# A change to a kernel

A Trainium2 kernel in Tile. Each change is traced through the code before it is run; then its result is given, and at the end why.

## The inputs

From the reference program:

~~~python
D_MODEL = 1024
BATCH = 1
SEQ = 512
DEPTH = 1
RET_HEADS = 4
RET_DK = 128
RET_DV = 128
RET_CHUNK = 128
ROPE_BASE = 10000.0
ATT_Q_HEADS = 8
ATT_KV_HEADS = 2
ATT_GROUP = ATT_Q_HEADS // ATT_KV_HEADS
ATT_HEAD_DIM = 64
WINDOW = 128
ATT_BLOCK = 128
NUM_BUCKETS = 32
MAX_DISTANCE = 128
N_EXPERTS = 32
TOP_K = 4
D_FF = D_MODEL
SWIGLU_ALPHA = 1.702
SWIGLU_LIMIT = 7.0
MOE_BLOCK = 128
PLE_DIM = 256
EPS = 1e-5
RET_WIDTH = RET_HEADS * RET_DV
ATT_WIDTH = ATT_Q_HEADS * ATT_HEAD_DIM
MIX_WIDTH = RET_WIDTH + ATT_WIDTH
IN_SIZES = (RET_HEADS * RET_DK, RET_HEADS * RET_DK, RET_HEADS * RET_DV, RET_WIDTH,
            ATT_Q_HEADS * ATT_HEAD_DIM, ATT_KV_HEADS * ATT_HEAD_DIM, ATT_KV_HEADS * ATT_HEAD_DIM)
IN_WIDTH = sum(IN_SIZES)
kernel_name = "hymba_retention_swa_sinks_moe_ple"
_drawn_inputs = setup_inputs
def setup_inputs(seed: int = 0) -> dict:
    key = jax.random.key(seed)
    ks = jax.random.split(key, 24)
    def nrm(k, shape, scale):
        return jax.random.normal(k, shape, jnp.float32) * scale
    return {
        "x": nrm(ks[0], (BATCH, SEQ, D_MODEL), 1.0),
        "p": nrm(ks[1], (DEPTH, BATCH, SEQ, PLE_DIM), 1.0),
        "positions": (jnp.arange(SEQ, dtype=jnp.int32)[None, :]
                      + jax.random.randint(ks[2], (BATCH, 1), 0, 1024, jnp.int32)),
        "rel_bias_table": nrm(ks[3], (NUM_BUCKETS, ATT_Q_HEADS), 0.5),
        "g_mix_norm": 1.0 + nrm(ks[4], (DEPTH, D_MODEL), 0.01),
        "w_in": nrm(ks[5], (DEPTH, D_MODEL, IN_WIDTH), D_MODEL ** -0.5),
        "b_in": nrm(ks[6], (DEPTH, IN_WIDTH), 0.01),
        "ret_norm_g": 1.0 + nrm(ks[7], (DEPTH, RET_HEADS, RET_DV), 0.01),
        "att_sinks": nrm(ks[8], (DEPTH, ATT_Q_HEADS), 0.5),
        "w_out": nrm(ks[9], (DEPTH, MIX_WIDTH, D_MODEL), MIX_WIDTH ** -0.5),
        "g_moe_norm": 1.0 + nrm(ks[10], (DEPTH, D_MODEL), 0.01),
        "w_router": nrm(ks[11], (DEPTH, D_MODEL, N_EXPERTS), D_MODEL ** -0.5),
        "b_router": nrm(ks[12], (DEPTH, N_EXPERTS), 0.01),
        "w_up": nrm(ks[13], (DEPTH, N_EXPERTS, D_MODEL, 2 * D_FF), D_MODEL ** -0.5),
        "b_up": nrm(ks[14], (DEPTH, N_EXPERTS, 2 * D_FF), 0.01),
        "w_down": nrm(ks[15], (DEPTH, N_EXPERTS, D_FF, D_MODEL), D_FF ** -0.5),
        "b_down": nrm(ks[16], (DEPTH, N_EXPERTS, D_MODEL), 0.01),
        "w_ple_gate": nrm(ks[17], (DEPTH, D_MODEL, D_MODEL), D_MODEL ** -0.5),
        "w_ple_proj": nrm(ks[18], (DEPTH, PLE_DIM, D_MODEL), PLE_DIM ** -0.5),
        "g_ple_norm": 1.0 + nrm(ks[19], (DEPTH, D_MODEL), 0.01),
        "g_final": 1.0 + nrm(ks[20], (D_MODEL,), 0.01),
    }
def setup_inputs(seed=0):
    import zlib
    import numpy as np
    out = dict(_drawn_inputs(seed))
    spreads = {}
    factors = {'ret_norm_g': 17.658,
     'att_sinks': 200.0,
     'b_router': 9.798,
     'b_up': 28.083,
     'b_down': 116.868,
     'g_ple_norm': 200.0,
     'g_final': 200.0,
     'g_mix_norm': 3.163,
     'b_in': 3.503,
     'g_moe_norm': 15.839}
    for name, (base, spread) in spreads.items():
        noise = np.random.default_rng([zlib.crc32(name.encode()), seed]).standard_normal(out[name].shape)
        drawn = base * np.exp(spread * noise) if base else spread * noise
        out[name] = __import__('jax').numpy.asarray(drawn.astype(out[name].dtype))
    for name, factor in factors.items():
        out[name] = (out[name] * factor).astype(out[name].dtype)
    return out
~~~

## The kernel

This version passes the check below. Parts that the changes do not touch are left out, as marked.

~~~python
import math
from contextlib import ExitStack
from types import SimpleNamespace
import numpy as np
import concourse.bass as bass
import concourse.tile as tile
from concourse import bass_utils, mybir
from concourse._compat import with_exitstack
F32 = mybir.dt.float32
F32R = mybir.dt.float32r
BF16 = mybir.dt.bfloat16
I32 = mybir.dt.int32
U32 = mybir.dt.uint32
AF = mybir.ActivationFunctionType
ALU = mybir.AluOpType
AX = mybir.AxisListType
PSUM = bass.MemoryType.PSUM
DRAM = bass.MemoryType.DRAM
P = 128
S = 512
NT = S // P
D = 1024
KD = D // P
E = 32
FF = 1024
HR = 4
NEG = -1.0e30
EPS = 1e-5
ALPHA = 1.702
LIMIT = 7.0
S_MAX = float(ALPHA * LIMIT / (1.0 + math.exp(-ALPHA * LIMIT)))
CAP = 96
RAW1, RAW2 = 3, 5
FAR = 1000.0
C_ID, C_CAUS, C_IOTA, C_TRI = 0, 128, 256, 384
C_INV, C_KS, C_OS, C_IO32, C_SEL, C_VB, C_BASE = 512, 576, 592, 608, 640, 672, 680
C_REV, C_N = 704, 1088
# ... lines 38 to 56 left out
    half = np.arange(64, dtype=np.float32)
# ... lines 58 to 72 left out
def hymba_kernel(ctx, tc, x, p, positions, rel_bias_table, g_mix_norm, w_in, b_in, ret_norm_g,
# ... lines 74 to 78 left out
    w_up, w_down, b_up, b_down = w_up[0], w_down[0], b_up[0], b_down[0]
    w_ple_gate, w_ple_proj = w_ple_gate[0], w_ple_proj[0]
    x_v = x.rearrange("(i p) d -> p i d", p=P)
    dram = ctx.enter_context(tc.tile_pool(name="dram", bufs=1, space=DRAM))
    acc = dram.tile([S + P, D], F32, name="acc")
    xg = dram.tile([S, D], F32, name="xg")
    rev_d = dram.tile([P, 8, 384], F32, name="rev_d")
    pos_d = dram.tile([E, P, NT], F32, name="pos_d")
    gate_d = dram.tile([E, P, NT], F32, name="gate_d")
    def pool(stack, name, bufs=1, space=None, side=None):
        kw = {}
        if space is not None:
            kw["space"] = space
        if side is not None:
            kw["side"] = side
        return stack.enter_context(tc.tile_pool(name=name, bufs=bufs, reuse_waits="tile", **kw))
    const = pool(ctx, "const")
    rawp = pool(ctx, "rawp", RAW1)
    whp = pool(ctx, "whp", 3)
    wlp = pool(ctx, "wlp", 3)
    small = pool(ctx, "small", 3)
    cst = const.tile([P, C_REV], F32, name="cst")
# ... lines 101 to 104 left out
    def raw_tile(dt=F32):
        pl_ = raw_pools[raw_count[0] % len(raw_pools)]
        raw_count[0] += 1
        return pl_.tile([P, 2048], dt, name="raw")
    def split(raw, parts=None, dst=None):
        if dst is None:
            wh = whp.tile([P, 2048], F32R, name="wh")
            wl = wlp.tile([P, 2048], F32R, name="wl")
# ... lines 113 to 122 left out
    def w_half(w, k0, c0):
        def load(t):
            nc.sync.dma_start(out=t.rearrange("p (k c) -> p k c", k=4),
                              in_=w[k0 * P:(k0 + 4) * P, c0:c0 + 512].rearrange("(k p) c -> p k c", p=P))
        return load
    def w_kv(t):
        nc.sync.dma_start(out=t.rearrange("p (k c) -> p k c", k=8),
                          in_=w_in[:, 2560:2816].rearrange("(k p) c -> p k c", p=P))
    def w_ret(h, k0):
        def load(t):
            tv = t.rearrange("p (k s c) -> p k s c", k=4, s=4)
            src = w_in[k0 * P:(k0 + 4) * P, :].rearrange("(k p) c -> p k c", p=P)
            for s in range(4):
                c0 = s * 512 + h * P
                nc.sync.dma_start(out=tv[:, :, s, :], in_=src[:, :, c0:c0 + P])
        return load
    def w_up_piece(e, k):
        def load(t):
            nc.sync.dma_start(out=t, in_=w_up[e, k * P:(k + 1) * P, :])
        return load
    def w_down_piece(e, f):
        def load(t):
            nc.sync.dma_start(out=t.rearrange("p (k c) -> p k c", k=2),
                              in_=w_down[e, f * 2 * P:(f + 1) * 2 * P, :].rearrange("(k p) c -> p k c", p=P))
        return load
    def w_proj_piece(t):
        nc.sync.dma_start(out=t.rearrange("p (k c) -> p k c", k=2),
                          in_=w_ple_proj.rearrange("(k p) c -> p k c", p=P))
    pieces = [w_ret(0, 0), w_ret(0, 4), w_kv, w_half(w_in, 0, 2048), w_half(w_in, 4, 2048)]
    for h in range(1, HR):
        pieces += [w_ret(h, 0), w_ret(h, 4)]
    n_first = len(pieces)
    for c in range(2):
        pieces += [w_half(w_out, 4, c * 512), w_half(w_out, 0, c * 512)]
    pieces += [w_up_piece(0, k) for k in range(8)]
    for e in range(1, E + 1):
        if e < E:
            pieces += [w_up_piece(e, k) for k in range(8)]
        pieces += [w_down_piece(e - 1, f) for f in range(4)]
    pieces += [w_proj_piece]
    for c in range(2):
        pieces += [w_half(w_ple_gate, 0, c * 512), w_half(w_ple_gate, 4, c * 512)]
    queue = []
    state = {"next": 0, "limit": n_first}
    def prefetch():
        if state["next"] < min(len(pieces), state["limit"]):
            t = raw_tile()
            pieces[state["next"]](t)
            queue.append(t)
            state["next"] += 1
    def next_piece(parts=None, dst=None):
        r = split(queue.pop(0), parts, dst)
        prefetch()
        return r
    def bcast(pl_, src, n, name, eng=None, bufs=1):
        t = pl_.tile([P, n], F32, name=name, bufs=bufs)
        (eng or nc.gpsimd).dma_start(out=t, in_=src.rearrange("(o n) -> o n", o=1).broadcast_to([P, n]))
        return t
    def rstd(ss, n, width, mul=None, table=False):
        v = small.tile([P, width], F32, name=f"rs_v{width}")
        y = small.tile([P, width], F32, name=f"rs_y{width}")
        t = small.tile([P, width], F32, name=f"rs_t{width}")
        nc.vector.tensor_scalar(v, ss, 1.0 / n, EPS, op0=ALU.mult, op1=ALU.add)
        if table:
            nc.scalar.activation(y, v, AF.Sqrt)
            nc.vector.reciprocal(out=y, in_=y)
        else:
            nc.vector.tensor_scalar(y.bitcast(I32), v.bitcast(I32), -0.5, float(0x5f3759df), op0=ALU.mult, op1=ALU.add)
        def vyy():
            if width == 1:
                nc.vector.scalar_tensor_tensor(t, in0=y, scalar=v, in1=y, op0=ALU.mult, op1=ALU.mult)
            else:
                nc.vector.tensor_tensor(out=t, in0=y, in1=y, op=ALU.mult)
                nc.vector.tensor_tensor(out=t, in0=t, in1=v, op=ALU.mult)
        vyy()
        nc.vector.tensor_scalar(t, t, -0.5, 1.5, op0=ALU.mult, op1=ALU.add)
        nc.vector.tensor_tensor(out=y, in0=y, in1=t, op=ALU.mult)
        if not table:
            vyy()
            w = small.tile([P, width], F32, name=f"rs_w{width}")
            nc.vector.tensor_scalar(w, t, 0.375, -1.25, op0=ALU.mult, op1=ALU.add)
            nc.vector.tensor_tensor(out=w, in0=w, in1=t, op=ALU.mult)
            nc.vector.scalar_tensor_tensor(y, in0=w, scalar=1.875, in1=y, op0=ALU.add, op1=ALU.mult)
        if mul is not None:
            nc.vector.tensor_tensor(out=y, in0=y, in1=mul, op=ALU.mult)
        return y
    def sumsq(src, junk):
        ss = small.tile([P, 1], F32, name="ss")
        nc.scalar.activation(junk, src, AF.Square, accum_out=ss)
        return ss
    def split_ps(t, hi, lo):
        nc.scalar.activation(hi, t, AF.Copy)
        nc.vector.tensor_tensor(out=lo, in0=t, in1=hi.bitcast(F32), op=ALU.subtract)
    def split_t(tp, src, hi, lo, n=KD):
        for g in range(0, n, 4):
            m = min(4, n - g)
            t = tp.tile([P, 4, P], F32, name="tp")
            for j in range(m):
                nc.tensor.transpose(out=t[:, j, :], in_=src[:, (g + j) * P:(g + j + 1) * P], identity=ident)
            split_ps(t[:, 0:m, :], hi[:, g:g + m, :], lo[:, g:g + m, :])
    def mm3(o, lhs, rhs, first, last):
        (ah, al), (bh, bl) = lhs, rhs
        nc.tensor.matmul(o, lhsT=ah, rhs=bh, start=first, stop=False)
        nc.tensor.matmul(o, lhsT=al, rhs=bh, start=False, stop=False)
        nc.tensor.matmul(o, lhsT=ah, rhs=bl, start=False, stop=last)
    def kslice(w, k):
        return w[:, k * 512:(k + 1) * 512]
    def flat(t):
        return t.rearrange("p a b -> p (a b)")
# ... lines 232 to 234 left out
    mixh = mixp.tile([P, KD, S], F32R, name="mix_h")
    mixl = mixp.tile([P, KD, S], F32R, name="mix_l")
    mm = pool(px, "mm", 2, PSUM)
    tp = pool(px, "tpp", 2, PSUM)
# ... lines 239 to 243 left out
    xh = actp.tile([P, KD, S], F32R, name="act_h")
    xl = actp.tile([P, KD, S], F32R, name="act_l")
    bias_c = const.tile([P, 16], F32, name="bias_c")
    pos_i = const.tile([P, NT], I32, name="pos_i")
    nx = ExitStack()
    n1 = pool(nx, "n1", 2)
    xts = [n1.tile([P, D], F32, name="xt", bufs=2) for _ in range(2)]
# ... lines 251 to 255 left out
    warm = small.tile([P, 1], F32, name="warm", bufs=1)
# ... lines 257 to 261 left out
    for i in range(NT):
        if i >= 2:
            xts.append(n1.tile([P, D], F32, name="xt", bufs=2))
            nc.sync.dma_start(out=xts[i], in_=x_v[:, i, :])
        r = rstd(sumsq(xts[i], n1.tile([P, D], F32, name="xn")), D, 1, table=True)
        xn = n1.tile([P, D], F32, name="xn")
# ... lines 268 to 271 left out
    at = pool(p1, "at")
# ... lines 273 to 275 left out
    cos = rot.tile([P, NT, 64], F32, name="cos")
    sin = rot.tile([P, NT, 64], F32, name="sin")
    nsin = rot.tile([P, NT, 64], F32, name="nsin")
    band = at.tile([P, 8, 256], F32, name="band")
    akT = at.tile([P, S], F32, name="akT")
    av = at.tile([P, NT, P], F32, name="av")
    aqT = at.tile([P, 4, S], F32, name="aqT")
    rng_b = rp.tile([P, 512], F32, name="rng_b", bufs=1)
    nc.gpsimd.dma_start(out=rng_b, in_=ret_norm_g.rearrange("o h d -> o (h d)").broadcast_to([P, 512]))
    def side_tables():
        rev_c = at2.tile([P, 512], F32, name="s_sb")[:, 0:384]
        nc.scalar.dma_start(out=rev_c, in_=consts[:, C_REV:C_N])
        tab = at2.tile([P, 512], F32, name="pT")[:, 0:P]
        nc.vector.memset(tab, 0.0)
        nc.vector.memset(tab[32:33, :], 1.0)
        tab8 = small.tile([32, 8, 1], F32, name="tab8", bufs=1)
        nc.gpsimd.dma_start(out=tab8, in_=rel_bias_table.rearrange("b (h o) -> b h o", o=1))
        nc.vector.tensor_copy(out=tab[0:32, :].rearrange("p (h r) -> p h r", r=16), in_=tab8.broadcast_to([32, 8, 16]))
        vec = at2.tile([P, 512], F32, name="pT")[:, 0:P]
# ... lines 295 to 299 left out
        t = tp.tile([P, 4, P], F32, name="tp")
        nc.tensor.transpose(out=t[:, 0, :], in_=vec, identity=ident)
        nc.vector.tensor_copy(out=bias_c, in_=t[:, 0, 0:16])
        t = tp.tile([P, 4, P], F32, name="tp")
        nc.tensor.matmul(t[:, 0:3, :], lhsT=tab, rhs=rev_c, start=True, stop=True)
        rev = at2.tile([P, 512], F32, name="s_sb")[:, 0:384]
# ... lines 306 to 309 left out
    def attention_in():
        wh, wl = next_piece()
        wkv = [w.rearrange("p (k c) -> p k c", k=8) for w in (wh, wl)]
        avT = at2.tile([P, S], F32, name="s_sb")
        for dst, c0, bcol in ((akT, 0, 4), (avT, P, 5)):
            ps = mm.tile([P, 512], F32, name="mm")
# ... lines 316 to 318 left out
        t = tp.tile([P, 4, P], F32, name="tp")
# ... lines 320 to 328 left out
        for j in range(4):
            ps = mm.tile([P, 512], F32, name="mm")
# ... lines 331 to 334 left out
    def rotary_tables():
        pos_f = small.tile([P, NT], F32, name="pos_f", bufs=1)
        nc.vector.tensor_copy(out=pos_f, in_=pos_i)
        ang = rp.tile([P, 2, 256], F32, name="qkT").rearrange("p a b -> p (a b)")[:, 0:256].rearrange("p (i d) -> p i d", i=NT)
# ... lines 339 to 345 left out
        for dst, shift in ((sin, 0.0), (cos, 0.25)):
            nrot = rp.tile([P, 2, P], F32, name="y").rearrange("p a (b d) -> p (a b) d", d=64)
# ... lines 348 to 362 left out
    def attention(nb):
        nk = 1 if nb == 0 else 2
        k0 = max(nb - 1, 0) * P
        o_sb = at2.tile([P, 512], F32, name="o_sb", bufs=1)
        for kv in range(2):
            rows = slice(kv * 64, kv * 64 + 64)
            o_ps = oap.tile([P, 4, P], F32, name="o_ps")
            sm = small.tile([P, 4], F32, name="sm")
            mx = small.tile([P, 4], F32, name="mx")
            nmx = small.tile([P, 4], F32, name="nmx")
            for gp in range(2):
                h0 = kv * 4 + gp * 2
                g2 = slice(gp * 2, gp * 2 + 2)
                s_ps = sps.tile([P, 512], F32, name="s_ps").rearrange("p (a b) -> p a b", a=2)
# ... lines 377 to 379 left out
                s_sb = at2.tile([P, S], F32, name="s_sb").rearrange("p (a b) -> p a b", a=2)
# ... lines 381 to 390 left out
                t = tp.tile([P, 4, P], F32, name="tp")
# ... lines 392 to 394 left out
                pT = at2.tile([P, 512], F32, name="pT").rearrange("p (a b) -> p a b", a=4)
# ... lines 396 to 400 left out
            es = small.tile([P, 4], F32, name="es")
# ... lines 402 to 414 left out
    def retention(h):
        bias = rp.tile([P, 4, P], F32, name="bias", bufs=1)
# ... lines 417 to 419 left out
        for grp in range(2):
            i0 = grp * 2
            u = rp.tile([P, 2, 512], F32, name="u")
            for ii in range(2):
                tok = slice((i0 + ii) * P, (i0 + ii + 1) * P)
                ps = mm.tile([P, 512], F32, name="mm")
# ... lines 426 to 428 left out
            ra = rp.tile([P, 2, 256], F32, name="ra")
            rb = rp.tile([P, 2, 256], F32, name="rb", bufs=1)
# ... lines 431 to 441 left out
            t = tp.tile([P, 4, P], F32, name="tp")
# ... lines 443 to 445 left out
            qkT = rp.tile([P, 2, 256], F32, name="qkT")
            nc.scalar.activation(flat(qkT), flat(t), AF.Copy)
            vs = rp.tile([P, 2, P], F32, name="vs")
            nc.gpsimd.tensor_tensor(out=vs, in0=u[:, :, 256:384], in1=ks[:, i2, h:h + 1].broadcast_to([P, 2, P]),
                                    op=ALU.mult)
            gt = rp.tile([P, 2, P], F32, name="gt")
# ... lines 452 to 455 left out
            o_ps = orp.tile([P, 4, P], F32, name="or_ps")
            for ii in range(2):
                n = i0 + ii
                cs = slice(ii * P, (ii + 1) * P)
                s_ps = sps.tile([P, 512], F32, name="s_ps")
                nc.tensor.matmul(s_ps[:, 0:P], lhsT=qkT[:, 1, cs], rhs=qkT[:, 0, cs], start=True, stop=True)
                sc = rp.tile([P, P], F32, name="sc")
# ... lines 463 to 466 left out
                if n < NT - 1:
                    st = sps.tile([P, 512], F32, name="s_ps")
                    nc.tensor.matmul(st[:, 0:P], lhsT=ra[:, ii, P:2 * P], rhs=vs[:, ii, :], start=True, stop=True)
                    r_new = rp.tile([P, P], F32, name="r_prev")
# ... lines 471 to 475 left out
            ss = small.tile([P, 2], F32, name="ss2")
            for ii in range(2):
                junk = rp.tile([P, P], F32, name="junk", bufs=1)
# ... lines 479 to 481 left out
            y = rp.tile([P, 2, P], F32, name="y")
            nc.vector.tensor_tensor(out=y, in0=o_ps[:, 0:2, :], in1=rs.rearrange("p (i o) -> p i o", o=1).broadcast_to([P, 2, P]),
                                    op=ALU.mult)
            nc.vector.tensor_tensor(out=y, in0=y, in1=gt, op=ALU.mult)
            t = tp.tile([P, 4, P], F32, name="tp")
            for ii in range(2):
                nc.tensor.transpose(out=t[:, ii, :], in_=y[:, ii, :], identity=ident)
            tok = slice(i0 * P, (i0 + 2) * P)
            split_ps(flat(t[:, 0:2, :]), mixh[:, h, tok], mixl[:, h, tok])
    rotary_tables()
# ... lines 492 to 500 left out
    retention(3)
    p1.close()
    raw2 = pool(right, "raw2", RAW2, side="right")
    rt = pool(right, "rt", side="right")
    raw_pools[:] = [rawp] * RAW1 + [raw2] * RAW2
    raw_count[0] = 0
    state["limit"] = len(pieces)
    for _ in range(RAW1 + RAW2):
        prefetch()
    ident_b = const.tile([P, P], BF16, name="ident_b")
    tri_b = const.tile([P, P], BF16, name="tri_b")
    ones_b = const.tile([P, P], BF16, name="ones_b")
    base_b = const.tile([P, 6], BF16, name="base_b")
# ... lines 514 to 517 left out
    sel = const.tile([64, E], F32R, name="sel")
    nc.scalar.activation(sel, cst[0:64, C_SEL:C_SEL + E], AF.Copy)
    iota = cst[:, C_IOTA:C_IOTA + P]
    io32 = cst[:, C_IO32:C_IO32 + E]
    vb = cst[:, C_VB:C_VB + 8].rearrange("p (i c) -> p i c", c=2)
    posm = rt.tile([P, NT, E], F32, name="posm")
    gates = rt.tile([P, NT, E], F32, name="gates")
    msk_b = rt.tile([P, NT, E], BF16, name="msk_b")
    v_all = rt.tile([P, NT, E, 6], BF16, name="v_all")
    nblk = rt.tile([P, E], I32, name="nblk")
    xe = [rt.tile([P, D], F32, name=f"xe{j}") for j in range(2)]
    for t in xe:
        nc.gpsimd.memset(t, 0.0)
    def fill_v(v, pos_neg, gate, r0, r1, eng):
        eng.tensor_copy(out=v[..., 3], in_=gate)
        eng.tensor_tensor(out=r0, in0=gate, in1=v[..., 3], op=ALU.subtract)
        eng.tensor_copy(out=v[..., 4], in_=r0)
        eng.tensor_tensor(out=r1, in0=r0, in1=v[..., 4], op=ALU.subtract)
        eng.tensor_copy(out=v[..., 5], in_=r1)
    tl = pool(px, "tl", 2)
    h1 = tl.tile([P, NT, D], F32, name="h1", bufs=1)
# ... lines 539 to 542 left out
    wr = tl.tile([P, KD, E], F32, name="wr", bufs=1)
# ... lines 544 to 548 left out
    def route_tile(i, logits):
        top_v = small.tile([P, 8], F32, name="top_v")
        top_i = small.tile([P, 8], U32, name="top_i")
        top_f = small.tile([P, 4], F32, name="top_f")
        nv = small.tile([P, 1], F32, name="nv")
        gk = small.tile([P, 4], F32, name="gk")
        gs = small.tile([P, 1], F32, name="gs")
        nc.vector.max(out=top_v, in_=logits)
        nc.vector.max_index(out=top_i, in_max=top_v, in_values=logits)
        nc.vector.tensor_copy(out=top_f, in_=top_i[:, 0:4])
        oh = tl.tile([P, 4, E], F32, name="oh")
        nc.vector.tensor_tensor(out=oh, in0=io32.rearrange("p (o e) -> p o e", o=1).broadcast_to([P, 4, E]),
                                in1=top_f.rearrange("p (k o) -> p k o", o=1).broadcast_to([P, 4, E]), op=ALU.is_equal)
        msk = tl.tile([P, E], F32, name="msk")
        nc.vector.tensor_reduce(out=msk, in_=oh.rearrange("p k e -> p e k"), op=ALU.add, axis=AX.X)
        nc.vector.tensor_copy(out=msk_b[:, i, :], in_=msk)
        nc.gpsimd.tensor_scalar(nv, top_v[:, 0:1], -1.0, None, op0=ALU.mult)
        nc.scalar.activation(gk, top_v[:, 0:4], AF.Exp, bias=nv, accum_out=gs)
        nc.vector.reciprocal(out=gs, in_=gs)
        nc.vector.tensor_scalar(gk, gk, gs, None, op0=ALU.mult)
        t = tp.tile([P, 4, P], F32, name="tp")
        o = t[:, 0, 0:E]
        for j in range(i):
            nc.tensor.matmul(o, lhsT=ones_b, rhs=msk_b[:, j, :], start=(j == 0), stop=False)
        nc.tensor.matmul(o, lhsT=tri_b, rhs=msk_b[:, i, :], start=(i == 0), stop=True)
        nc.vector.scalar_tensor_tensor(posm[:, i, :], in0=msk, scalar=-FAR, in1=o, op0=ALU.mult, op1=ALU.add)
        nc.vector.tensor_scalar(v_all[:, i, :, 2], o, -1.0, None, op0=ALU.mult)
        og = tl.tile([P, 4, E], F32, name="og", bufs=1)
        nc.gpsimd.tensor_tensor(out=og, in0=oh, in1=gk.rearrange("p (k o) -> p k o", o=1).broadcast_to([P, 4, E]), op=ALU.mult)
        nc.vector.tensor_reduce(out=gates[:, i, :], in_=og.rearrange("p k e -> p e k"), op=ALU.add, axis=AX.X)
        fill_v(v_all[:, i], None, gates[:, i, :], tl.tile([P, E], F32, name="r0"), tl.tile([P, E], F32, name="r1"), nc.gpsimd)
# ... lines 580 to 582 left out
    for c in range(2):
        cs = slice(c * 512, (c + 1) * 512)
        ws = {1: next_piece(), 0: next_piece()}
        for i in range(NT):
            tok = slice(i * P, (i + 1) * P)
            ps = mm.tile([P, 512], F32, name="mm") if i % 2 == 0 else sps.tile([P, 512], F32, name="s_ps")
# ... lines 589 to 593 left out
            t = tp.tile([P, 4, P], F32, name="tp")
# ... lines 595 to 597 left out
            hs[i][c] = small.tile([P, 1], F32, name="hs", bufs=8)
            nc.scalar.activation(tl.tile([P, 512], F32, name="junk", bufs=1), h1[:, i, cs], AF.Square, accum_out=hs[i][c])
            hT[i][c] = tl.tile([P, 4, P], F32, name="hT", bufs=5)
            nc.scalar.activation(hT[i][c], t, AF.Copy)
            if c == 1:
                lg = oap.tile([P, 4, P], F32, name="o_ps")[:, 0, 0:E]
                for k in range(KD):
                    nc.tensor.matmul(lg, lhsT=hT[i][k // 4][:, k % 4, :], rhs=wr[:, k, :], start=(k == 0), stop=(k == KD - 1))
                nc.vector.tensor_tensor(out=hs[i][0], in0=hs[i][0], in1=hs[i][1], op=ALU.add)
                r = rstd(hs[i][0], D, 1)
                logits = tl.tile([P, E], F32, name="logits")
                nc.vector.scalar_tensor_tensor(logits, in0=lg, scalar=r, in1=b_rt, op0=ALU.mult, op1=ALU.add)
                xn = tl.tile([P, D], F32, name="xn")
                nc.vector.scalar_tensor_tensor(xn, in0=h1[:, i, :], scalar=r, in1=g_moe, op0=ALU.mult, op1=ALU.mult)
                nc.sync.dma_start(out=xg[tok, :], in_=xn)
                nc.sync.dma_start(out=acc[tok, :], in_=h1[:, i, :])
                route_tile(i, logits)
    R = SimpleNamespace()
    def route(posm_ap, v_ap):
        sm = R.sb.tile([P, NT, P], BF16, name="slot_m")
        nc.vector.tensor_tensor(out=sm, in0=iota.rearrange("p (o s) -> p o s", o=1).broadcast_to([P, NT, P]),
                                in1=posm_ap.broadcast_to([P, NT, P]), op=ALU.is_equal)
        t = R.tp.tile([P, 4, P], F32, name="tp")
        o = t[:, 0, 0:6]
        nc.tensor.matmul(o, lhsT=ident_b, rhs=base_b, start=True, stop=False)
        for i in range(NT):
            nc.tensor.matmul(o, lhsT=sm[:, i, :], rhs=v_ap[:, i, :], start=False, stop=(i == NT - 1))
        idx = small.tile([P, 1], I32, name="idx", bufs=4)
        ig = small.tile([P, 2], F32, name="ig", bufs=4)
        nc.vector.tensor_reduce(out=ig, in_=o.rearrange("p (a b) -> p a b", a=2), op=ALU.add, axis=AX.X)
        nc.vector.tensor_copy(out=idx, in_=ig[:, 0:1])
        return idx, ig[:, 1:2]
    def gather(idx, dst, n):
        nc.gpsimd.indirect_dma_start(out=dst[0:n, :], out_offset=None, in_=xg,
                                     in_offset=bass.IndirectOffsetOnAxis(ap=idx[0:n, :], axis=0),
                                     bounds_check=S - 1, oob_is_err=False)
    def prep(src):
        h, l = R.sb.tile([P, KD, P], F32R, name="xTh"), R.sb.tile([P, KD, P], F32R, name="xTl")
        split_t(R.tp, src, h, l)
        return h, l
    def up(xT, piece, e=None):
        h = R.up.tile([P, 2048], F32, name="up")
        for n in range(4):
            cs = slice(n * 512, (n + 1) * 512)
            if e is not None:
                nc.tensor.matmul(h[:, cs], lhsT=sel[:, e:e + 1].broadcast_to([64, P]), rhs=R.bias_up[:, cs], start=True,
                                 stop=False)
        for k in range(KD):
            wh, wl = piece(k)
            for a, w in ((xT[0], wh), (xT[1], wh), (xT[0], wl)):
                for n in range(4):
                    cs = slice(n * 512, (n + 1) * 512)
                    nc.tensor.matmul(h[:, cs], lhsT=a[:, k, :], rhs=w[:, cs],
                                     start=(e is None and k == 0 and a is xT[0] and w is wh),
                                     stop=(k == KD - 1 and w is wl))
        return h
    def act(h):
        hv = h.rearrange("p (c t) -> p c t", t=2)
        sg = R.sb.tile([P, FF], F32, name="sg", bufs=1)
        ln = R.sb.tile([P, FF], F32, name="ln", bufs=1)
        a = R.sb.tile([P, FF], F32, name="a", bufs=1)
        nc.scalar.activation(sg, hv[:, :, 0], AF.Silu, scale=ALPHA)
        nc.vector.tensor_scalar(ln, hv[:, :, 1], LIMIT + 1.0, 1.0 - LIMIT, op0=ALU.min, op1=ALU.max)
        nc.vector.scalar_tensor_tensor(a, in0=sg, scalar=S_MAX, in1=ln, op0=ALU.min, op1=ALU.mult)
        return a
    def act_t(a):
        h, l = R.sb.tile([P, KD, P], F32R, name="aTh"), R.sb.tile([P, KD, P], F32R, name="aTl")
        for g in range(2):
            t = R.tp.tile([P, 4, P], F32, name="tp")
            for j in range(4):
                k = g * 4 + j
                nc.tensor.transpose(out=t[:, j, :], in_=a[:, k * P:(k + 1) * P], identity=ident)
            g4 = slice(g * 4, g * 4 + 4)
            nc.scalar.activation(h[:, g4, :], t, AF.Copy, scale=1.0 / ALPHA)
            nc.vector.scalar_tensor_tensor(flat(l[:, g4, :]), in0=flat(t), scalar=1.0 / ALPHA,
                                           in1=flat(h[:, g4, :]).bitcast(F32), op0=ALU.mult, op1=ALU.subtract)
        return h, l
    def down(aT, piece, gate):
        o = R.dn.tile([P, D], F32, name="dn")
        for f in range(4):
            wh, wl = piece(f)
            for kk in range(2):
                k = f * 2 + kk
                for a, w in ((aT[0], wh), (aT[1], wh), (aT[0], wl)):
                    for n in range(2):
                        nc.tensor.matmul(o[:, n * 512:(n + 1) * 512], lhsT=a[:, k, :],
                                         rhs=w[:, kk * 1024 + n * 512:kk * 1024 + (n + 1) * 512],
                                         start=(k == 0 and a is aT[0] and w is wh), stop=(k == KD - 1 and w is wl))
        y = R.sb.tile([P, D], F32, name="y")
        nc.scalar.activation(y, o, AF.Copy, scale=gate)
        return y
    def scatter(y, idx, n):
        nc.gpsimd.indirect_dma_start(out=acc, out_offset=bass.IndirectOffsetOnAxis(ap=idx[0:n, :], axis=0),
                                     in_=y[0:n, :], in_offset=None, compute_op=ALU.add)
    R.sb, R.tp = tl, tp
    routes = {}
    def static_route(e):
        routes[e] = route(posm[:, :, e:e + 1], v_all[:, :, e, :])
        gather(routes[e][0], xe[e % 2], CAP)
    static_route(0)
    first = [next_piece(), next_piece()]
    static_route(1)
    t = tp.tile([P, 4, P], F32, name="tp")
    o = t[:, 0, 0:E]
    for j in range(NT):
        nc.tensor.matmul(o, lhsT=ones_b, rhs=msk_b[:, j, :], start=(j == 0), stop=(j == NT - 1))
    nb_f = tl.tile([P, NT, E], F32, name="nb_f", bufs=1)
    for j in range(NT):
        nc.vector.tensor_scalar(nb_f[:, j, :], o, float(CAP + j * P), None, op0=ALU.is_gt)
    nb_s = tl.tile([P, E], F32, name="msk")
    nc.vector.tensor_reduce(out=nb_s, in_=nb_f.rearrange("p j e -> p e j"), op=ALU.add, axis=AX.X)
    nc.vector.tensor_copy(out=nblk, in_=nb_s)
    nb_m = small.tile([P, 1], F32, name="nb_m", bufs=1)
    nc.vector.tensor_reduce(out=nb_m, in_=nb_s, op=ALU.max, axis=AX.X)
    any_blk = rt.tile([P, 1], I32, name="any_blk")
    nc.vector.tensor_copy(out=any_blk, in_=nb_m)
    px.close()
    def open_pools(stack, tag):
        R.sb = pool(stack, f"{tag}_sb", 2)
        R.up = pool(stack, f"{tag}_up", 1, PSUM)
        R.dn = pool(stack, f"{tag}_dn", 1, PSUM)
        R.tp = pool(stack, f"{tag}_tp", 2, PSUM)
    mx = ctx.enter_context(ExitStack())
    late = pool(mx, "late")
    open_pools(mx, "moe")
    bias_up = late.tile([64, 2048], F32R, name="bias_up")
    R.bias_up = bias_up
    for half in range(2):
        cs = slice(half * 1024, (half + 1) * 1024)
        stage = R.sb.tile([P, D], F32, name="y")
        hi = R.sb.tile([P, D], F32R, name="bh", bufs=1)
        for j in range(2):
            nc.gpsimd.dma_start(out=stage[j * E:(j + 1) * E, :], in_=b_up[:, cs])
        st = stage[0:64, :]
        sv = st.rearrange("p (c t) -> p c t", t=2)[:, :, 1]
        nc.vector.tensor_scalar(sv, sv, 1.0, None, op0=ALU.add)
        nc.scalar.activation(hi[0:64, :], st, AF.Copy)
        nc.scalar.activation(bias_up[0:E, cs], st[0:E, :], AF.Copy)
        nc.vector.tensor_tensor(out=bias_up[E:64, cs], in0=st[E:64, :], in1=hi[E:64, :].bitcast(F32), op=ALU.subtract)
    xT = prep(xe[0])
    aT = None
    for e in range(E + 1):
        if e < E:
            h = up(xT, lambda k: first.pop(0) if first else next_piece(), e)
            a = act(h)
            if e + 1 < E:
                xT = prep(xe[(e + 1) % 2])
            if e + 2 < E:
                static_route(e + 2)
        if e > 0:
            y = down(aT, lambda f: next_piece(), routes[e - 1][1])
            scatter(y, routes[e - 1][0], CAP)
        if e < E:
            aT = act_t(a)
    mx.close()
    any_v = nc.values_load(any_blk[0:1, 0:1], min_val=0, max_val=NT)
    with tc.If(any_v > 0), ExitStack() as sx:
        open_pools(sx, "ovf")
        ov = pool(sx, "ovf")
        for i in range(NT):
            nc.gpsimd.dma_start(out=pos_d.rearrange("e p i -> p e i")[:, :, i], in_=posm[:, i, :])
            nc.gpsimd.dma_start(out=gate_d.rearrange("e p i -> p e i")[:, :, i], in_=gates[:, i, :])
        pe = ov.tile([P, NT], F32, name="pe")
        ge = ov.tile([P, NT], F32, name="ge")
        with tc.For_i(0, E, 1) as ev:
            n_e = nc.values_load(nblk[0:1, bass.ds(ev, 1)], min_val=0, max_val=NT)
            nc.sync.dma_start(out=pe, in_=pos_d[bass.ds(ev, 1), :, :].rearrange("o p i -> p (o i)"))
            nc.sync.dma_start(out=ge, in_=gate_d[bass.ds(ev, 1), :, :].rearrange("o p i -> p (o i)"))
            nc.vector.tensor_scalar(pe, pe, -float(CAP - P), None, op0=ALU.add)
            with tc.For_i(0, n_e, 1):
                nc.vector.tensor_scalar(pe, pe, -float(P), None, op0=ALU.add)
                v = ov.tile([P, NT, 6], BF16, name="v")
# ... lines 770 to 772 left out
                fill_v(v, None, ge, ov.tile([P, NT], F32, name="r0"), ov.tile([P, NT], F32, name="r1"), nc.vector)
                idx, gate = route(pe.rearrange("p (i o) -> p i o", o=1), v)
                nc.gpsimd.memset(xe[0], 0.0)
                gather(idx, xe[0], P)
                xTd = prep(xe[0])
                def up_piece(k):
                    t = ov.tile([P, 2048], F32, name="raw", bufs=2)
                    nc.sync.dma_start(out=t, in_=w_up[bass.ds(ev, 1), k * P:(k + 1) * P, :].rearrange("o p c -> p (o c)"))
                    return split(t)
                def dn_piece(f):
                    t = ov.tile([P, 2048], F32, name="raw", bufs=2)
                    for kk in range(2):
                        r0 = (f * 2 + kk) * P
                        nc.sync.dma_start(out=t[:, kk * D:(kk + 1) * D],
                                          in_=w_down[bass.ds(ev, 1), r0:r0 + P, :].rearrange("o p c -> p (o c)"))
                    return split(t)
                bu = ov.tile([P, 2048], F32, name="bu")
                nc.sync.dma_start(out=bu, in_=b_up[bass.ds(ev, 1), :].broadcast_to([P, 2048]))
                hd = up(xTd, up_piece)
                nc.vector.tensor_tensor(out=bu, in0=hd, in1=bu, op=ALU.add)
                buv = bu.rearrange("p (c t) -> p c t", t=2)[:, :, 1]
                nc.vector.tensor_scalar(buv, buv, 1.0, None, op0=ALU.add)
                scatter(down(act_t(act(bu)), dn_piece, gate), idx, P)
    ep = pool(ctx, "ep")
    ep2 = pool(ctx, "ep2", 2)
    mm = pool(ctx, "mm_e", 4, PSUM)
    tp = pool(ctx, "tp_e", 2, PSUM)
    h2 = ep.tile([P, NT, D], F32, name="h2")
    for i in range(NT):
        nc.sync.dma_start(out=h2[:, i, :], in_=acc[i * P:(i + 1) * P, :])
    tmp = raw_tile()
    p_sb = tmp[:, 0:D].rearrange("p (i d) -> p i d", i=NT)
    nc.scalar.dma_start(out=p_sb, in_=p.rearrange("(i p) d -> p i d", p=P))
    g_ple, g_fin = xe
    for t, g in ((g_ple, g_ple_norm[0]), (g_fin, g_final)):
        nc.scalar.dma_start(out=t, in_=g.rearrange("(o n) -> o n", o=1).broadcast_to([P, D]))
    ph = ep.tile([P, 2, S], F32R, name="ph")
    pl = ep.tile([P, 2, S], F32R, name="pl")
    for i in range(NT):
        split_t(tp, p_sb[:, i, :], ph[:, :, i * P:(i + 1) * P], pl[:, :, i * P:(i + 1) * P], n=2)
    proj = ep.tile([P, NT, D], F32, name="proj")
    b3 = ep.tile([3 * E, D], F32R, name="b3")
    b3s = tmp[:, D:2 * D]
    for j in range(3):
        nc.scalar.dma_start(out=b3s[j * E:(j + 1) * E, :], in_=b_down)
    b3h = ep2.tile([P, D], F32, name="o")
    nc.scalar.activation(b3[0:2 * E, :], b3s[0:2 * E, :], AF.Copy)
    nc.scalar.activation(b3h.bitcast(F32R)[2 * E:3 * E, :], b3s[2 * E:3 * E, :], AF.Copy)
    nc.vector.tensor_tensor(out=b3[2 * E:3 * E, :], in0=b3s[2 * E:3 * E, :], in1=b3h[2 * E:3 * E, :], op=ALU.subtract)
    g3T = ep.tile([3 * E, NT, P], F32R, name="g3T")
    for i in range(NT):
        g3 = ep2.tile([P, 3, E], F32R, name="g3")
        for j in (0, 2):
            nc.gpsimd.tensor_copy(out=g3[:, j, :], in_=gates[:, i, :])
        nc.gpsimd.tensor_tensor(out=g3[:, 1, :], in0=gates[:, i, :], in1=g3[:, 0, :].bitcast(F32), op=ALU.subtract)
        t = tp.tile([P, 4, P], F32, name="tp")
        nc.tensor.transpose(out=t[0:3 * E, 0, :], in_=flat(g3).bitcast(F32), identity=ident)
        nc.scalar.activation(g3T[:, i, :], t[0:3 * E, 0, :], AF.Copy)
    wh, wl = next_piece()
    gb = [raw_tile(), raw_tile()]
    for i in range(NT):
        tok = slice(i * P, (i + 1) * P)
        for c in range(2):
            ps = mm.tile([P, 512], F32, name="mm")
            nc.tensor.matmul(ps, lhsT=g3T[:, i, :], rhs=b3[:, c * 512:(c + 1) * 512], start=True, stop=True)
            nc.vector.tensor_copy(out=gb[i // 2][:, (i % 2) * D + c * 512:(i % 2) * D + (c + 1) * 512], in_=ps)
            ps = mm.tile([P, 512], F32, name="mm")
            for k in range(2):
                mm3(ps, (ph[:, k, tok], pl[:, k, tok]), [w[:, k * D + c * 512:k * D + (c + 1) * 512] for w in (wh, wl)],
                    k == 0, k == 1)
            nc.scalar.activation(proj[:, i, c * 512:(c + 1) * 512], ps, AF.Copy)
    ws = [[next_piece() for _ in range(2)]]
    ws.append([next_piece(), next_piece(dst=(raw_tile(F32R), raw_tile(F32R)))])
    for i in range(NT):
        tok = slice(i * P, (i + 1) * P)
        nc.vector.tensor_tensor(out=h2[:, i, :], in0=h2[:, i, :], in1=gb[i // 2][:, (i % 2) * D:(i % 2 + 1) * D], op=ALU.add)
        hh = ep2.tile([P, KD, P], F32R, name="hh")
        hl = ep2.tile([P, KD, P], F32R, name="hl")
        split_t(tp, h2[:, i, :], hh, hl)
        for c in range(2):
            cs = slice(c * 512, (c + 1) * 512)
            ps = mm.tile([P, 512], F32, name="mm")
            for k in range(KD):
                mm3(ps, (hh[:, k, :], hl[:, k, :]), [kslice(w, k % 4) for w in ws[c][k // 4]], k == 0, k == KD - 1)
            sig = ep2.tile([P, 512], F32, name="sig", bufs=1)
            nc.scalar.activation(sig, ps, AF.Sigmoid)
            nc.vector.tensor_tensor(out=proj[:, i, cs], in0=proj[:, i, cs], in1=sig, op=ALU.mult)
        r = rstd(sumsq(proj[:, i, :], ep2.tile([P, D], F32, name="o")), D, 1)
        o = ep2.tile([P, D], F32, name="o")
        nc.vector.scalar_tensor_tensor(o, in0=proj[:, i, :], scalar=r, in1=g_ple, op0=ALU.mult, op1=ALU.mult)
        nc.vector.tensor_tensor(out=h2[:, i, :], in0=h2[:, i, :], in1=o, op=ALU.add)
        r = rstd(sumsq(h2[:, i, :], ep2.tile([P, D], F32, name="o")), D, 1)
        o = ep2.tile([P, D], F32, name="o")
        nc.vector.scalar_tensor_tensor(o, in0=h2[:, i, :], scalar=r, in1=g_fin, op0=ALU.mult, op1=ALU.mult)
        nc.sync.dma_start(out=out[0, tok, :], in_=o)
_INS = ['x', 'p', 'positions', 'rel_bias_table', 'g_mix_norm', 'w_in', 'b_in', 'ret_norm_g', 'att_sinks', 'w_out',
        'g_moe_norm', 'w_router', 'b_router', 'w_up', 'b_up', 'w_down', 'b_down', 'w_ple_gate', 'w_ple_proj',
        'g_ple_norm', 'g_final']
_OUTS = [((1, 512, 1024), 'float32')]
def kernel(**inputs):
# ... lines 873 to 879 left out
    for name, a in [(n, inputs[n]) for n in _INS] + [("consts", _constants())]:
        a = _np.ascontiguousarray(a)
        arrays[f"in_{name}_dram"] = a
        args.append(nc.dram_tensor(f"in_{name}_dram", a.shape, _mybir.dt.from_np(a.dtype), kind="ExternalInput").ap())
    for i, (shape, dtype) in enumerate(_OUTS):
        dt = _mybir.dt.from_np(_np.dtype(dtype))
        args.append(nc.dram_tensor(f"out_{i}_dram", shape, dt, kind="ExternalOutput").ap())
# ... lines 887 to 891 left out
~~~

## The check

Each version is built for the chip and then run in the instruction-level simulator with its race detector on. The run must end, and the outputs must be finite and agree with the reference within bounds. A version can fail by a data race, a semaphore race, a deadlock, NaN or inf, wrong values, a read of memory that it has not written, or a refusal by the build. The simulator fills memory that was never written with NaN and refuses most reads of bytes that still belong to an earlier tile. Tile gives a tile its slot at its first write; tiles of one tag take their slots in the order in which the code first writes them, while other ready work may be reordered; a deadlock over slots is found when the kernel is built.

## Change 1, to the kernel above

~~~diff
--- before.py
+++ after.py
@@ -159,14 +159,17 @@
         if e < E:
             pieces += [w_up_piece(e, k) for k in range(8)]
         pieces += [w_down_piece(e - 1, f) for f in range(4)]
+    n_moe = len(pieces)
     pieces += [w_proj_piece]
     for c in range(2):
         pieces += [w_half(w_ple_gate, 0, c * 512), w_half(w_ple_gate, 4, c * 512)]
     queue = []
     state = {"next": 0, "limit": n_first}
-    def prefetch():
+    def prefetch(after=None):
         if state["next"] < min(len(pieces), state["limit"]):
             t = raw_tile()
+            if after is not None:
+                nc.scalar.activation(t[:, 0:1], after[:, 0:1], AF.Copy)
             pieces[state["next"]](t)
             queue.append(t)
             state["next"] += 1
@@ -504,7 +507,7 @@
     rt = pool(right, "rt", side="right")
     raw_pools[:] = [rawp] * RAW1 + [raw2] * RAW2
     raw_count[0] = 0
-    state["limit"] = len(pieces)
+    state["limit"] = n_moe
     for _ in range(RAW1 + RAW2):
         prefetch()
     ident_b = const.tile([P, P], BF16, name="ident_b")
@@ -614,7 +617,7 @@
                 route_tile(i, logits)
     R = SimpleNamespace()
     def route(posm_ap, v_ap):
-        sm = R.sb.tile([P, NT, P], BF16, name="slot_m")
+        sm = R.sa.tile([P, NT, P], BF16, name="slot_m")
         nc.vector.tensor_tensor(out=sm, in0=iota.rearrange("p (o s) -> p o s", o=1).broadcast_to([P, NT, P]),
                                 in1=posm_ap.broadcast_to([P, NT, P]), op=ALU.is_equal)
         t = R.tp.tile([P, 4, P], F32, name="tp")
@@ -632,7 +635,7 @@
                                      in_offset=bass.IndirectOffsetOnAxis(ap=idx[0:n, :], axis=0),
                                      bounds_check=S - 1, oob_is_err=False)
     def prep(src):
-        h, l = R.sb.tile([P, KD, P], F32R, name="xTh"), R.sb.tile([P, KD, P], F32R, name="xTl")
+        h, l = R.sa.tile([P, KD, P], F32R, name="xTh"), R.sa.tile([P, KD, P], F32R, name="xTl")
         split_t(R.tp, src, h, l)
         return h, l
     def up(xT, piece, e=None):
@@ -689,7 +692,7 @@
     def scatter(y, idx, n):
         nc.gpsimd.indirect_dma_start(out=acc, out_offset=bass.IndirectOffsetOnAxis(ap=idx[0:n, :], axis=0),
                                      in_=y[0:n, :], in_offset=None, compute_op=ALU.add)
-    R.sb, R.tp = tl, tp
+    R.sa, R.sb, R.tp = tl, tl, tp
     routes = {}
     def static_route(e):
         routes[e] = route(posm[:, :, e:e + 1], v_all[:, :, e, :])
@@ -713,43 +716,11 @@
     nc.vector.tensor_copy(out=any_blk, in_=nb_m)
     px.close()
     def open_pools(stack, tag):
+        R.sa = pool(stack, f"{tag}_sa", 2)
         R.sb = pool(stack, f"{tag}_sb", 2)
         R.up = pool(stack, f"{tag}_up", 1, PSUM)
         R.dn = pool(stack, f"{tag}_dn", 1, PSUM)
         R.tp = pool(stack, f"{tag}_tp", 2, PSUM)
-    mx = ctx.enter_context(ExitStack())
-    late = pool(mx, "late")
-    open_pools(mx, "moe")
-    bias_up = late.tile([64, 2048], F32R, name="bias_up")
-    R.bias_up = bias_up
-    for half in range(2):
-        cs = slice(half * 1024, (half + 1) * 1024)
-        stage = R.sb.tile([P, D], F32, name="y")
-        hi = R.sb.tile([P, D], F32R, name="bh", bufs=1)
-        for j in range(2):
-            nc.gpsimd.dma_start(out=stage[j * E:(j + 1) * E, :], in_=b_up[:, cs])
-        st = stage[0:64, :]
-        sv = st.rearrange("p (c t) -> p c t", t=2)[:, :, 1]
-        nc.vector.tensor_scalar(sv, sv, 1.0, None, op0=ALU.add)
-        nc.scalar.activation(hi[0:64, :], st, AF.Copy)
-        nc.scalar.activation(bias_up[0:E, cs], st[0:E, :], AF.Copy)
-        nc.vector.tensor_tensor(out=bias_up[E:64, cs], in0=st[E:64, :], in1=hi[E:64, :].bitcast(F32), op=ALU.subtract)
-    xT = prep(xe[0])
-    aT = None
-    for e in range(E + 1):
-        if e < E:
-            h = up(xT, lambda k: first.pop(0) if first else next_piece(), e)
-            a = act(h)
-            if e + 1 < E:
-                xT = prep(xe[(e + 1) % 2])
-            if e + 2 < E:
-                static_route(e + 2)
-        if e > 0:
-            y = down(aT, lambda f: next_piece(), routes[e - 1][1])
-            scatter(y, routes[e - 1][0], CAP)
-        if e < E:
-            aT = act_t(a)
-    mx.close()
     any_v = nc.values_load(any_blk[0:1, 0:1], min_val=0, max_val=NT)
     with tc.If(any_v > 0), ExitStack() as sx:
         open_pools(sx, "ovf")
@@ -772,9 +743,10 @@
                 nc.vector.tensor_scalar(v[:, :, 2], pe, -1.0, -FAR, op0=ALU.mult, op1=ALU.add)
                 fill_v(v, None, ge, ov.tile([P, NT], F32, name="r0"), ov.tile([P, NT], F32, name="r1"), nc.vector)
                 idx, gate = route(pe.rearrange("p (i o) -> p i o", o=1), v)
-                nc.gpsimd.memset(xe[0], 0.0)
-                gather(idx, xe[0], P)
-                xTd = prep(xe[0])
+                xd = R.sb.tile([P, D], F32, name="y")
+                nc.gpsimd.memset(xd, 0.0)
+                gather(idx, xd, P)
+                xTd = prep(xd)
                 def up_piece(k):
                     t = ov.tile([P, 2048], F32, name="raw", bufs=2)
                     nc.sync.dma_start(out=t, in_=w_up[bass.ds(ev, 1), k * P:(k + 1) * P, :].rearrange("o p c -> p (o c)"))
@@ -793,33 +765,70 @@
                 buv = bu.rearrange("p (c t) -> p c t", t=2)[:, :, 1]
                 nc.vector.tensor_scalar(buv, buv, 1.0, None, op0=ALU.add)
                 scatter(down(act_t(act(bu)), dn_piece, gate), idx, P)
+    mx = ctx.enter_context(ExitStack())
+    late = pool(mx, "late")
+    open_pools(mx, "moe")
+    bias_up = late.tile([64, 2048], F32R, name="bias_up")
+    R.bias_up = bias_up
+    for half in range(2):
+        cs = slice(half * 1024, (half + 1) * 1024)
+        stage = R.sb.tile([P, D], F32, name="y")
+        hi = R.sa.tile([P, D], F32R, name="bh", bufs=1)
+        for j in range(2):
+            nc.gpsimd.dma_start(out=stage[j * E:(j + 1) * E, :], in_=b_up[:, cs])
+        st = stage[0:64, :]
+        sv = st.rearrange("p (c t) -> p c t", t=2)[:, :, 1]
+        nc.vector.tensor_scalar(sv, sv, 1.0, None, op0=ALU.add)
+        nc.scalar.activation(hi[0:64, :], st, AF.Copy)
+        nc.scalar.activation(bias_up[0:E, cs], st[0:E, :], AF.Copy)
+        nc.vector.tensor_tensor(out=bias_up[E:64, cs], in0=st[E:64, :], in1=hi[E:64, :].bitcast(F32), op=ALU.subtract)
+    xT = prep(xe[0])
+    aT = None
+    for e in range(E + 1):
+        if e < E:
+            h = up(xT, lambda k: first.pop(0) if first else next_piece(), e)
+            a = act(h)
+            if e + 1 < E:
+                xT = prep(xe[(e + 1) % 2])
+            if e + 2 < E:
+                static_route(e + 2)
+        if e > 0:
+            y = down(aT, lambda f: next_piece(), routes[e - 1][1])
+            scatter(y, routes[e - 1][0], CAP)
+            if e >= E - 1:
+                state["limit"] = n_moe + (3 if e == E - 1 else 0)
+                if e == E - 1:
+                    for _ in range(3):
+                        prefetch(after=y)
+                y_last = y
+        if e < E:
+            aT = act_t(a)
+    mx.close()
     ep = pool(ctx, "ep")
+    ph = ep.tile([P, 2, S], F32R, name="ph")
+    pl = ep.tile([P, 2, S], F32R, name="pl")
+    proj = ep.tile([P, NT, D], F32, name="proj")
+    g3T = ep.tile([3 * E, NT, P], F32R, name="g3T")
+    b3 = ep.tile([3 * E, D], F32R, name="b3")
     ep2 = pool(ctx, "ep2", 2)
     mm = pool(ctx, "mm_e", 4, PSUM)
     tp = pool(ctx, "tp_e", 2, PSUM)
-    h2 = ep.tile([P, NT, D], F32, name="h2")
-    for i in range(NT):
-        nc.sync.dma_start(out=h2[:, i, :], in_=acc[i * P:(i + 1) * P, :])
     tmp = raw_tile()
     p_sb = tmp[:, 0:D].rearrange("p (i d) -> p i d", i=NT)
-    nc.scalar.dma_start(out=p_sb, in_=p.rearrange("(i p) d -> p i d", p=P))
+    nc.sync.dma_start(out=p_sb, in_=p.rearrange("(i p) d -> p i d", p=P))
+    b3s = tmp[:, D:2 * D]
+    for j in range(3):
+        nc.sync.dma_start(out=b3s[j * E:(j + 1) * E, :], in_=b_down)
     g_ple, g_fin = xe
     for t, g in ((g_ple, g_ple_norm[0]), (g_fin, g_final)):
-        nc.scalar.dma_start(out=t, in_=g.rearrange("(o n) -> o n", o=1).broadcast_to([P, D]))
-    ph = ep.tile([P, 2, S], F32R, name="ph")
-    pl = ep.tile([P, 2, S], F32R, name="pl")
+        nc.sync.dma_start(out=t, in_=g.rearrange("(o n) -> o n", o=1).broadcast_to([P, D]))
     for i in range(NT):
         split_t(tp, p_sb[:, i, :], ph[:, :, i * P:(i + 1) * P], pl[:, :, i * P:(i + 1) * P], n=2)
-    proj = ep.tile([P, NT, D], F32, name="proj")
-    b3 = ep.tile([3 * E, D], F32R, name="b3")
-    b3s = tmp[:, D:2 * D]
-    for j in range(3):
-        nc.scalar.dma_start(out=b3s[j * E:(j + 1) * E, :], in_=b_down)
-    b3h = ep2.tile([P, D], F32, name="o")
     nc.scalar.activation(b3[0:2 * E, :], b3s[0:2 * E, :], AF.Copy)
-    nc.scalar.activation(b3h.bitcast(F32R)[2 * E:3 * E, :], b3s[2 * E:3 * E, :], AF.Copy)
-    nc.vector.tensor_tensor(out=b3[2 * E:3 * E, :], in0=b3s[2 * E:3 * E, :], in1=b3h[2 * E:3 * E, :], op=ALU.subtract)
-    g3T = ep.tile([3 * E, NT, P], F32R, name="g3T")
+    b3h = ep2.tile([P, D], F32R, name="b3h", bufs=1)
+    nc.scalar.activation(b3h[2 * E:3 * E, :], b3s[2 * E:3 * E, :], AF.Copy)
+    nc.vector.tensor_tensor(out=b3[2 * E:3 * E, :], in0=b3s[2 * E:3 * E, :], in1=b3h[2 * E:3 * E, :].bitcast(F32),
+                            op=ALU.subtract)
     for i in range(NT):
         g3 = ep2.tile([P, 3, E], F32R, name="g3")
         for j in (0, 2):
@@ -828,6 +837,7 @@
         t = tp.tile([P, 4, P], F32, name="tp")
         nc.tensor.transpose(out=t[0:3 * E, 0, :], in_=flat(g3).bitcast(F32), identity=ident)
         nc.scalar.activation(g3T[:, i, :], t[0:3 * E, 0, :], AF.Copy)
+    state["limit"] = len(pieces)
     wh, wl = next_piece()
     gb = [raw_tile(), raw_tile()]
     for i in range(NT):
@@ -841,14 +851,19 @@
                 mm3(ps, (ph[:, k, tok], pl[:, k, tok]), [w[:, k * D + c * 512:k * D + (c + 1) * 512] for w in (wh, wl)],
                     k == 0, k == 1)
             nc.scalar.activation(proj[:, i, c * 512:(c + 1) * 512], ps, AF.Copy)
+    h2 = [ep2.tile([P, D], F32, name="h2", bufs=4) for _ in range(NT)]
+    nc.sync.dma_start(out=h2[0], in_=acc[0:P, :])
+    prefetch(after=y_last)
+    for i in range(1, NT):
+        nc.sync.dma_start(out=h2[i], in_=acc[i * P:(i + 1) * P, :])
     ws = [[next_piece() for _ in range(2)]]
     ws.append([next_piece(), next_piece(dst=(raw_tile(F32R), raw_tile(F32R)))])
     for i in range(NT):
         tok = slice(i * P, (i + 1) * P)
-        nc.vector.tensor_tensor(out=h2[:, i, :], in0=h2[:, i, :], in1=gb[i // 2][:, (i % 2) * D:(i % 2 + 1) * D], op=ALU.add)
+        nc.vector.tensor_tensor(out=h2[i], in0=h2[i], in1=gb[i // 2][:, (i % 2) * D:(i % 2 + 1) * D], op=ALU.add)
         hh = ep2.tile([P, KD, P], F32R, name="hh")
         hl = ep2.tile([P, KD, P], F32R, name="hl")
-        split_t(tp, h2[:, i, :], hh, hl)
+        split_t(tp, h2[i], hh, hl)
         for c in range(2):
             cs = slice(c * 512, (c + 1) * 512)
             ps = mm.tile([P, 512], F32, name="mm")
@@ -860,10 +875,10 @@
         r = rstd(sumsq(proj[:, i, :], ep2.tile([P, D], F32, name="o")), D, 1)
         o = ep2.tile([P, D], F32, name="o")
         nc.vector.scalar_tensor_tensor(o, in0=proj[:, i, :], scalar=r, in1=g_ple, op0=ALU.mult, op1=ALU.mult)
-        nc.vector.tensor_tensor(out=h2[:, i, :], in0=h2[:, i, :], in1=o, op=ALU.add)
-        r = rstd(sumsq(h2[:, i, :], ep2.tile([P, D], F32, name="o")), D, 1)
+        nc.vector.tensor_tensor(out=h2[i], in0=h2[i], in1=o, op=ALU.add)
+        r = rstd(sumsq(h2[i], ep2.tile([P, D], F32, name="o")), D, 1)
         o = ep2.tile([P, D], F32, name="o")
-        nc.vector.scalar_tensor_tensor(o, in0=h2[:, i, :], scalar=r, in1=g_fin, op0=ALU.mult, op1=ALU.mult)
+        nc.vector.scalar_tensor_tensor(o, in0=h2[i], scalar=r, in1=g_fin, op0=ALU.mult, op1=ALU.mult)
         nc.sync.dma_start(out=out[0, tok, :], in_=o)
 _INS = ['x', 'p', 'positions', 'rel_bias_table', 'g_mix_norm', 'w_in', 'b_in', 'ret_norm_g', 'att_sinks', 'w_out',
         'g_moe_norm', 'w_router', 'b_router', 'w_up', 'b_up', 'w_down', 'b_down', 'w_ple_gate', 'w_ple_proj',
~~~

### Trace

1. The hunks in order:
 - `n_moe` marks the pieces before `w_proj_piece`. `prefetch(after=None)` may first write `t[:, 0:1]` of a raw tile on ScalarE.
 - `state["limit"] = n_moe` holds back the last five pieces.
 - `slot_m`, `xTh`, `xTl` and `bh` move to a pool `R.sa`. `open_pools` opens it, and before that it is `tl`.
 - The expert loop moves behind the `tc.If`. In the overflow body `xd` (tag `y` of `R.sb`) replaces `xe[0]`.
 - The loop's tail changes the limit, prefetches three pieces and keeps `y_last`.
 - The epilogue reorders `ep`, gives `b3h` its own tag, turns `h2` into four `ep2` tiles, and moves loads from the scalar to the sync queue.
 - `prefetch(after=y_last)` stands after `mx.close()`.

2. Piece counts. After `raw_count[0] = 0` the pieces are 4 of `w_out`, 8 of `w_up` 0, 31 × 12 and a last 4, which is 388. The last four down pieces have indices 384 to 387, raw slots 0 to 3. At e = 31 `down(30)` consumes 380 to 383 (slots 4 to 7), leaving four queued. With the limit at n_moe + 3, three prefetches take 388, 389, 390 in slots 4, 5, 6, all already split. At e = 32 the limit is still n_moe + 3 during `down(31)` and `next` is n_moe + 3 too, so the four `next_piece` calls add nothing and pop 384 to 387 in order.

3. Epilogue slots. `tmp` is slot 7. With `limit = len(pieces)`, `next_piece()` pops `w_proj_piece` and prefetches the fourth piece into slot 0. `gb` takes 1 and 2, and `prefetch(after=y_last)` takes 3. The queue is then halves 1, 2, 3, 4, matching the order used by `ws`. The two `raw_tile(F32R)` take slots 4 and 5, holding `w_proj` and half 1, both split before. No raw slot is claimed while live.

4. The new ScalarE copies. `nc.scalar.activation(t[:, 0:1], after[:, 0:1], AF.Copy)` is F32 SBUF to F32 SBUF, legal. All 128 rows of `y` are written by `nc.scalar.activation(y, o, AF.Copy, scale=gate)`. The load that follows overwrites the column in the same tracked tile, so the write-after-write edge is generated. The value copied never reaches arithmetic.

5. Overflow before the static experts. Does anything live across the `If` get clobbered? `xe[0]` and `xe[1]` already hold the gathers of experts 0 and 1; the body now uses `xd = R.sb.tile([P, D], F32, name="y")`, zeroed by `nc.gpsimd.memset(xd, 0.0)` before its gather. So `xe` is untouched. `idx` and `ig` have four slots, two held by routes 0 and 1; the body needs one of each. `acc` only receives additions, in another order, which changes rounding alone.

6. `first` holds two `wh` and two `wl` tiles across the `If`, and both tags have three slots. Does `split(t)` in the loop starve? Each `up_piece` or `dn_piece` needs one `wh` and one `wl`, used by its matmuls and then released. Slots come from a free pool, so the third slot serves every trip. Throughput falls, but no cycle appears. A strict rotation would land on a held slot, and no printed line asks for that.

7. PSUM. `ovf` and `moe` each take 4 + 2 + 2 banks; `sx` exits before `mx` opens. `mm_e` and `tp_e` take six after `mx.close()`. The bank count stays at eight.

8. SBUF. New `ep`: 4096 + 4096 + 16384 + 2048 + 4096 = 30720. New `ep2`: g3 768, b3h 4096, h2 16384, hh and hl 16384, sig 2048, o 8192, in all 47872. Together they are 78592. The overflow phase, over the same permanent pools, needs slot_m 2048, xT 16384, sg/ln/a 12288, aT 16384, y 8192, raw 16384, bu 8192, which is 79872 plus small tiles. That phase keeps its size from the passing code and exceeds the epilogue, so the epilogue fits even with unseen constants. The moe phase is late 8192, sa 22528, sb 36864, which is 67584 and fits too.

9. Does the epilogue read something unwritten? `b3s` rows 0 to 95 come from three DMAs, `b3h[2 * E:3 * E, :]` from ScalarE, and the subtraction reads the same rows, all starting at partition 64. `h2[i]` is filled from `acc` before its first add; the dependency on `acc` orders the scatters first. `g_ple, g_fin = xe` are overwritten after the last `prep`, a tracked reuse. All have writers.

10. The riskiest access: `y_last` is a tile of `moe_sb`, and `mx.close()` precedes `prefetch(after=y_last)`. The tag `y` gives slots to the two stages and then to 32 outputs alternately, so the last output sits in the second slot. `late` plus `sa` is 8192 + 22528 = 30720, exactly the size of `ep`. If both stacks start at one address, only `ep2` overlies `moe_sb`; the placement of tags inside a pool is not printed. Probably `g3` or `h2[0]` overlies `y_last`.

11. Can that overlay overwrite `y_last` before the copy? Scheduling happens on leaving the context, and the release of a tile depends on all its accessors, the late copy included. With `reuse_waits="tile"` an overlaying tile waits for that release. The copy is then ordered before the overlay.

12. Does that order close a cycle? Suppose `g3` waits for the copy. ScalarE's program order puts `g3T` activations before the copy, and they need `g3`. The copy itself needs only `y_last`, a free raw slot (index 387, split before `down(31)` finishes) and, in its tag, the first write of `tmp`, a sync DMA with no dependence on `ep2`. Ready work may be reordered, so the copy can be issued before the blocked activations. Likewise `h2[0]`'s load waits for the copy, while the copy does not wait for it; the raw load follows the copy. No cycle is forced. What stays open is whether the builder accepts an access after the pool has closed, on which no printed line speaks.

13. Partly hidden bodies, `split` among them, keep their call forms; nothing printed contradicts them.

14. Weighing. Piece order, slots, space, banks and writers all close. The one real exposure is the read of `y_last` after `mx.close()`: it would show as a refusal, a slot deadlock or a stale read. The rule that a release depends on all accessors, together with the copy being ready early, closes it. The forecast is that the version passes, with moderate confidence.

Verdict before the run: it passes the check (chance of passing: 60 in 100).

### Result

The version deadlocked.

~~~text
DeadlockException: Deadlock detected!
Tile raw_3153 (needed by I-3154, InstDMACopy from kernel.py::141) is waiting for a slot of tag 'raw' (without tag= or offset=, a tile's tag is its name) of pool 'rawp' (bufs=3); all of that tag's slots are held by raw_2021, raw_2027, raw_2177.
Tile raw_3117 (needed by I-3118, InstDMACopy from kernel.py::141) is waiting for a slot of tag 'raw' (without tag= or offset=, a tile's tag is its name) of pool 'raw2' (bufs=5); all of that tag's slots are held by raw_1976, raw_1978, raw_2183, raw_2598, raw_2604.
Tile wh_2779 (needed by I-2659, BassTileConditionalBlock from kernel.py::725) is waiting for a slot of tag 'wh' (without tag= or offset=, a tile's tag is its name) of pool 'whp' (bufs=3); only 2 of that tag's slots are held (by wh_2594, wh_2600), but this control-flow block can't start until as many are free as its body uses.
If the tiles on a line above must be live at the same time, raise bufs= for their tag or give some of them another tag.
  line 902, in kernel: with _tile.TileContext(nc) as tc:
~~~

## Trying a fix

The third line names the root: `wh_2779`, needed by the conditional block I-2659, finds two of three `wh` slots held, by `wh_2594` and `wh_2600`. Those are the splits of `first = [next_piece(), next_piece()]`, whose matmuls the change moved behind `tc.If(any_v > 0)`. The body makes 8 + 4 splits per trip, so it reserves all three slots; step 6 wrongly let one suffice. The block waits for the matmuls, and they stand behind it. The two `raw` lines follow: all 3 + 5 slots hold loaded pieces whose splits need `wh` tiles behind the block, so `raw_3153` and `raw_3117` wait. No split tile may cross the block. Splitting in `up`, behind it, cures `wh` and `wl` together and needs no fourth slots. `idx` and `ig` are safe: two of four held, one needed.

~~~diff
--- before.py
+++ after.py
@@ -699,5 +699,4 @@
         gather(routes[e][0], xe[e % 2], CAP)
     static_route(0)
-    first = [next_piece(), next_piece()]
     static_route(1)
     t = tp.tile([P, 4, P], F32, name="tp")
@@ -787,5 +786,5 @@
     for e in range(E + 1):
         if e < E:
-            h = up(xT, lambda k: first.pop(0) if first else next_piece(), e)
+            h = up(xT, lambda k: next_piece(), e)
             a = act(h)
             if e + 1 < E:
~~~

With no `wh` or `wl` tile live across the block, it can reserve three of each. Eight loaded `raw` tiles still cross it, but the body draws `raw` from `ov`. Piece order and the raw rotation stay the same, and no space is added. The remaining risk is the late read of `y_last`: tracing evidently got past it, since the failure came on leaving the context, but its slot order was not proven. Passing is likely. Chance of passing: 80 in 100.

The patched version passed the check.

The run confirms the cause: with no split tile live across the block, the build orders, and the late read of `y_last` passes too (not run on a chip). The patch cures the fault for the check. It gives up splitting two pieces, and starting the two loads behind them, before the `If`. The message shows only that one free slot is too few for the body. That the body reserves all three is inferred from its twelve splits, and no run tried more slots.

## Why change 1 failed

The rule comes from the message: the block "can't start until as many are free as its body uses". It agrees with Tile's documented behaviour, by which everything inside an `If` is scheduled as one discrete unit. Before the change the expert loop stood ahead of the `If` and consumed both tiles of `first`, so neither crossed the block.

On a chip. The build stops while the instructions are being ordered, so no program exists and nothing reaches a chip.

The trace in hindsight. Step 6 asked the right question and closed it wrongly: "the third slot serves every trip. Throughput falls, but no cycle appears." It assumed that the body takes slots one tile at a time, as straight-line code does. Its last sentence dismissed the holding of slots because no printed line asked for strict rotation, which was not the matter at issue.

Step 10 named the wrong riskiest access: the read of `y_last` after `mx.close()` is in the patched version too, and that run shows no fault from it. Where step 14 says that slots close, it repeats step 6. Step 8's sums hold, and space was not the fault.

To carry over. When a change moves code behind a `tc.If`, list every tile written before the block and read or written in it or after it. Where the body also uses that tile's tag, check that the tag has enough further slots for the whole body to start at once.
